# Retune of the second directly gathered token block in the PEER stage: block size, padded slots, scratch layout, and the sum back into the residual

A Trainium2 kernel in raw Bass, reviewed for correctness before it was run.

## The reference

~~~python
import jax, jax.numpy as jnp
from jax import lax
import numpy as np
D_MODEL = 2048
BATCH = 1
SEQ = 512
DEPTH = 1
PLE_DIM = 256
MLA_HEADS = 8
QK_NOPE = 128
QK_ROPE = 64
V_HEAD = 128
Q_LORA = 512
KV_LORA = 256
ROPE_THETA = 10000.0
Q_BLOCK = 128
SGU_GROUPS = 8
SGU_GROUP_DIM = 128
CHUNK = 128
MLA_WIDTH = MLA_HEADS * V_HEAD
SGU_WIDTH = SGU_GROUPS * SGU_GROUP_DIM
MIX_WIDTH = MLA_WIDTH + SGU_WIDTH
OFF_CKV = Q_LORA
OFF_KR = Q_LORA + KV_LORA
OFF_U = OFF_KR + QK_ROPE
OFF_V = OFF_U + SGU_WIDTH
IN_COLS = OFF_V + SGU_WIDTH
PEER_HEADS = 8
PEER_KEYS = 128
PEER_QDIM = 256
PEER_TOPK = 16
N_EXPERTS = PEER_KEYS * PEER_KEYS
EPS = 1e-6
kernel_name = "hymba_mla_sgu_peer_ple_block"
def rmsnorm(x, g):
    xf = x.astype(jnp.float32)
    y = xf * lax.rsqrt(jnp.mean(xf * xf, axis=-1, keepdims=True) + EPS)
    return (y * g.astype(jnp.float32)).astype(x.dtype)
def layernorm(x, g, b):
    xf = x.astype(jnp.float32)
    mu = jnp.mean(xf, axis=-1, keepdims=True)
    xc = xf - mu
    y = xc * lax.rsqrt(jnp.mean(xc * xc, axis=-1, keepdims=True) + EPS)
    return (y * g.astype(jnp.float32) + b.astype(jnp.float32)).astype(x.dtype)
def rope(x, pos):
    half = x.shape[-1] // 2
    freqs = ROPE_THETA ** (-jnp.arange(half, dtype=jnp.float32) / half)
    ang = pos.astype(jnp.float32)[..., None] * freqs
    cos = jnp.cos(ang)[:, :, None, :]
    sin = jnp.sin(ang)[:, :, None, :]
    xf = x.astype(jnp.float32)
    x1, x2 = xf[..., :half], xf[..., half:]
    out = jnp.concatenate([x1 * cos - x2 * sin, x2 * cos + x1 * sin], axis=-1)
    return out.astype(x.dtype)
def causal_block_attention(q, k, v):
    B, S, H, Dq = q.shape
    nb = S // Q_BLOCK
    scale = Dq ** -0.5
    qb = jnp.moveaxis(q.reshape(B, nb, Q_BLOCK, H, Dq), 1, 0)
    k_pos = jnp.arange(S)
    def one(args):
        q_blk, start = args
        s = jnp.einsum('bqhd,bkhd->bhqk', q_blk, k, preferred_element_type=jnp.float32) * scale
        q_pos = start + jnp.arange(Q_BLOCK)
        mask = k_pos[None, :] <= q_pos[:, None]
        s = jnp.where(mask[None, None], s, -jnp.inf)
        pr = jax.nn.softmax(s, axis=-1)
        return jnp.einsum('bhqk,bkhd->bqhd', pr.astype(v.dtype), v)
    starts = jnp.arange(nb) * Q_BLOCK
    out = lax.map(one, (qb, starts))
    return jnp.moveaxis(out, 0, 1).reshape(B, S, H, v.shape[-1])
def mla(c_q, c_kv, k_r, pos, g_cq, w_uq, g_ckv, w_ukv):
    B, S, _ = c_q.shape
    q = (rmsnorm(c_q, g_cq) @ w_uq).reshape(B, S, MLA_HEADS, QK_NOPE + QK_ROPE)
    kv = (rmsnorm(c_kv, g_ckv) @ w_ukv).reshape(B, S, MLA_HEADS, QK_NOPE + V_HEAD)
    q_nope, q_rope = q[..., :QK_NOPE], rope(q[..., QK_NOPE:], pos)
    k_nope, v = kv[..., :QK_NOPE], kv[..., QK_NOPE:]
    k_rope = rope(k_r[:, :, None, :], pos)
    q = jnp.concatenate([q_nope, q_rope], axis=-1)
    k = jnp.concatenate([k_nope, jnp.broadcast_to(k_rope, (B, S, MLA_HEADS, QK_ROPE))], axis=-1)
    o = causal_block_attention(q, k, v)
    return o.reshape(B, S, MLA_WIDTH)
def chunked_sgu(u, v, g_ln, b_ln, w_s, b_s):
    B, S, _ = u.shape
    nc = S // CHUNK
    u = jax.nn.gelu(u).reshape(B, nc, CHUNK, SGU_GROUPS, SGU_GROUP_DIM)
    v = layernorm(jax.nn.gelu(v).reshape(B, S, SGU_GROUPS, SGU_GROUP_DIM), g_ln, b_ln)
    v = v.reshape(B, nc, CHUNK, SGU_GROUPS, SGU_GROUP_DIM)
    w = w_s * jnp.tril(jnp.ones((CHUNK, CHUNK), dtype=w_s.dtype))[None]
    mixed = jnp.einsum('gts,bcsgd->bctgd', w, v) + jnp.transpose(b_s)[None, None, :, :, None]
    return (u * mixed).reshape(B, S, SGU_WIDTH)
def peer(a, w_q, k1, k2, u_exp, v_exp):
    B, S, D = a.shape
    half = PEER_QDIM // 2
    q = (a @ w_q).reshape(B, S, PEER_HEADS, PEER_QDIM)
    s1 = jnp.einsum('bshd,hnd->bshn', q[..., :half], k1, preferred_element_type=jnp.float32)
    s2 = jnp.einsum('bshd,hnd->bshn', q[..., half:], k2, preferred_element_type=jnp.float32)
    t1, i1 = lax.top_k(s1, PEER_TOPK)
    t2, i2 = lax.top_k(s2, PEER_TOPK)
    cand = (t1[..., :, None] + t2[..., None, :]).reshape(B, S, PEER_HEADS, PEER_TOPK * PEER_TOPK)
    cand_idx = (i1[..., :, None] * PEER_KEYS + i2[..., None, :]).reshape(B, S, PEER_HEADS, PEER_TOPK * PEER_TOPK)
    top, sel = lax.top_k(cand, PEER_TOPK)
    experts = jnp.take_along_axis(cand_idx, sel, axis=-1)
    gates = jax.nn.softmax(top, axis=-1)
    nc = S // CHUNK
    def to_chunks(t):
        return jnp.moveaxis(t.reshape((B, nc, CHUNK) + t.shape[2:]), 1, 0)
    def one(args):
        a_c, e_c, g_c = args
        u_sel = jnp.take(u_exp, e_c, axis=0)
        h = jnp.einsum('bthkd,btd->bthk', u_sel, a_c, preferred_element_type=jnp.float32)
        w = (g_c * jax.nn.gelu(h)).astype(a_c.dtype)
        v_sel = jnp.take(v_exp, e_c, axis=0)
        return jnp.einsum('bthk,bthkd->btd', w, v_sel)
    out = lax.map(one, (to_chunks(a), to_chunks(experts), to_chunks(gates)))
    return jnp.moveaxis(out, 0, 1).reshape(B, S, D)
def setup_inputs(seed: int = 0) -> dict:
    key = jax.random.key(seed)
    ks = iter(jax.random.split(key, 40))
    def nrm(shape, scale):
        return jax.random.normal(next(ks), shape, dtype=jnp.float32) * scale
    def gain(shape):
        return 1.0 + nrm(shape, 0.02)
    L = DEPTH
    x = nrm((BATCH, SEQ, D_MODEL), 1.0)
    p = nrm((DEPTH, BATCH, SEQ, PLE_DIM), 1.0)
    positions = (jax.random.randint(next(ks), (BATCH, 1), 0, 4096, dtype=jnp.int32)
                 + jnp.arange(SEQ, dtype=jnp.int32)[None, :])
    return {
        "x": x,
        "p": p,
        "positions": positions,
        "g_mix": gain((L, D_MODEL)),
        "w_in": nrm((L, D_MODEL, IN_COLS), D_MODEL ** -0.5),
        "g_cq": gain((L, Q_LORA)),
        "w_uq": nrm((L, Q_LORA, MLA_HEADS * (QK_NOPE + QK_ROPE)), Q_LORA ** -0.5),
        "g_ckv": gain((L, KV_LORA)),
        "w_ukv": nrm((L, KV_LORA, MLA_HEADS * (QK_NOPE + V_HEAD)), KV_LORA ** -0.5),
        "g_ln_sgu": gain((L, SGU_GROUPS, SGU_GROUP_DIM)),
        "b_ln_sgu": nrm((L, SGU_GROUPS, SGU_GROUP_DIM), 0.02),
        "w_sgu": nrm((L, SGU_GROUPS, CHUNK, CHUNK), CHUNK ** -0.5),
        "b_sgu": gain((L, SGU_GROUPS, CHUNK)),
        "g_out_attn": gain((L, MLA_WIDTH)),
        "g_out_sgu": gain((L, SGU_WIDTH)),
        "w_out": nrm((L, MIX_WIDTH, D_MODEL), MIX_WIDTH ** -0.5),
        "g_ffn": gain((L, D_MODEL)),
        "w_peer_q": nrm((L, D_MODEL, PEER_HEADS * PEER_QDIM), D_MODEL ** -0.5),
        "peer_k1": nrm((L, PEER_HEADS, PEER_KEYS, PEER_QDIM // 2), (PEER_QDIM // 2) ** -0.5),
        "peer_k2": nrm((L, PEER_HEADS, PEER_KEYS, PEER_QDIM // 2), (PEER_QDIM // 2) ** -0.5),
        "peer_u": nrm((L, N_EXPERTS, D_MODEL), D_MODEL ** -0.5),
        "peer_v": nrm((L, N_EXPERTS, D_MODEL), PEER_HEADS ** -0.5),
        "g_ple": gain((L, D_MODEL)),
        "w_ple_gate": nrm((L, D_MODEL, D_MODEL), D_MODEL ** -0.5),
        "w_ple_proj": nrm((L, PLE_DIM, D_MODEL), PLE_DIM ** -0.5),
        "g_final": gain((D_MODEL,)),
    }
def reference(x, p, positions, g_mix, w_in, g_cq, w_uq, g_ckv, w_ukv, g_ln_sgu, b_ln_sgu,
              w_sgu, b_sgu, g_out_attn, g_out_sgu, w_out, g_ffn, w_peer_q, peer_k1, peer_k2,
              peer_u, peer_v, g_ple, w_ple_gate, w_ple_proj, g_final):
    h = x
    for i in range(DEPTH):
        z = rmsnorm(h, g_mix[i]) @ w_in[i]
        c_q = z[..., :OFF_CKV]
        c_kv = z[..., OFF_CKV:OFF_KR]
        k_r = z[..., OFF_KR:OFF_U]
        u = z[..., OFF_U:OFF_V]
        v = z[..., OFF_V:]
        o_attn = rmsnorm(mla(c_q, c_kv, k_r, positions, g_cq[i], w_uq[i], g_ckv[i], w_ukv[i]),
                         g_out_attn[i])
        o_sgu = rmsnorm(chunked_sgu(u, v, g_ln_sgu[i], b_ln_sgu[i], w_sgu[i], b_sgu[i]),
                        g_out_sgu[i])
        h = h + jnp.concatenate([o_attn, o_sgu], axis=-1) @ w_out[i]
        h = h + peer(rmsnorm(h, g_ffn[i]), w_peer_q[i], peer_k1[i], peer_k2[i], peer_u[i], peer_v[i])
        gate = jax.nn.sigmoid(rmsnorm(h, g_ple[i]) @ w_ple_gate[i])
        h = h + gate * (p[i] @ w_ple_proj[i])
    return rmsnorm(h, g_final)
_drawn_inputs = setup_inputs
def setup_inputs(seed=0):
    import zlib
    import numpy as np
    out = dict(_drawn_inputs(seed))
    spreads = {}
    factors = {'g_cq': 3.633,
     'g_ckv': 2.765,
     'g_ln_sgu': 23.554,
     'b_ln_sgu': 25.01,
     'b_sgu': 16.718,
     'g_out_attn': 10.805,
     'g_out_sgu': 11.006,
     'g_ffn': 10.756,
     'g_ple': 64.0,
     'g_final': 7.494}
    for name, (base, spread) in spreads.items():
        noise = np.random.default_rng([zlib.crc32(name.encode()), seed]).standard_normal(out[name].shape)
        drawn = base * np.exp(spread * noise) if base else spread * noise
        out[name] = __import__('jax').numpy.asarray(drawn.astype(out[name].dtype))
    for name, factor in factors.items():
        out[name] = (out[name] * factor).astype(out[name].dtype)
    return out
~~~

## The kernel before

This version passed the check below.

Parts that the change does not touch are left out, as marked.

~~~python
import math
import concourse.bass as bass
from concourse import mybir
from contextlib import ExitStack, contextmanager
P = 128
T = 512
NT = T // P
D = 2048
KD = D // P
HEADS = 8
ROPE_D = 64
QL, KVL = 512, 256
KQ, KKV = QL // P, KVL // P
SGU_TILES = 8
TOPK = 16
KEYS = 128
EPS = 1e-6
BT = 32
TA = T - P
TD = TA - BT
NTD = NT - 1
SETS = P // BT
A_PICKS = HEADS * TOPK
B_PICKS = A_PICKS // SETS
PICKS = A_PICKS + B_PICKS
GROUP = 8
NGROUPS = KEYS // GROUP
BACK = [0, 1, 2, 3]
WIDE = 2048 // GROUP
HEAD_U = 4
ROUTE_U = HEAD_U * HEADS
ADDS_FIRST = 164
FIRST_PICK, LAST_PICK = ROUTE_U + 4, KEYS - GROUP - 2
U_PICKS, LATE = 64, 4
FIRST_SLOT = 2
def u_step(c):
# ... lines 37 to 42 left out
ROW_AT, ROW_USED, ROW_TURN = [], [], []
# ... lines 44 to 48 left out
WARM = 14
SGU_ORDER = [4, 5, 6, 7, 0, 1, 2, 3]
SCALE = float(128 + ROPE_D) ** -0.5
PI = math.pi
PI_BELOW = 3.1415925
# ... lines 54 to 60 left out
ROUND = 12582912.0
STREAM = [("v", [1, 1, 1, 4] * 2), ("c", [1] * 7), ("u", [1] * 8), ("uq", [4] * 3), ("ukv", [8] * 2),
# ... lines 63 to 65 left out
CUM = {-2: 0, -1: 0}
# ... lines 67 to 72 left out
NSLOTS = _n
# ... lines 74 to 76 left out
RAW_PREV, RAW_LANDED = [], []
# ... lines 78 to 81 left out
RAW_LATE = RAW_LANDED[S0["proj"]] - (8 * S0["proj"] + 16)
GAINS = {}
# ... lines 84 to 87 left out
NGAINS = _c
# ... lines 89 to 104 left out
def trunk_layer(nc, a, stream, out, gates_dram, pre_dram):
    F, R, U32, I32 = mybir.dt.float32, mybir.dt.float32r, mybir.dt.uint32, mybir.dt.int32
    ACT = mybir.ActivationFunctionType
    ALU = mybir.AluOpType
    AX = mybir.AxisListType.X
    base = (nc.sbuf_base + 31) // 32 * 32
    KB = 1024
# ... lines 112 to 142 left out
    ACT_AT = [W0, W0 + 24 * KB]
# ... lines 144 to 181 left out
    sq = [at(f"sq{i}", [T], F, C0 + (4 + 2 * i) * KB) for i in range(2)]
    gates_r = at("gates_r", [NT, P], F, C0)
    idx_d = at("idx_d", [NTD, P], U32, C0 + 2 * KB)
    idx_s = at("idx_s", [P], U32, C0 + 2 * KB + 1536)
    pre_in = [at(f"pre_in{i}", [TD], F, C0 + 2 * KB * i) for i in range(2)]
    gate_in = [at(f"gate_in{i}", [TD], F, C0 + 4 * KB + 1536 * i) for i in range(2)]
    ut = [at(f"ut{i}", [TD], F, C0 + 7 * KB + 1536 * i) for i in range(2)]
    ssum = at("ssum", [T], F, C0 + 8 * KB)
    rstd = at("rstd", [T], F, C0 + 10 * KB)
    ident = at("ident", [P], F, C0 + 12 * KB)
    iota = at("iota", [TOPK], F, C0 + 12 * KB + 512)
    idx_b = at("idx_b", [B_PICKS], U32, C0 + 12 * KB + 576)
    gates_b = at("gates_b", [B_PICKS], F, C0 + 14 * KB + 1472)
    dots_b = at("dots_b", [B_PICKS], F, C0 + 12 * KB + 704)
    pick_wb = at("pick_wb", [B_PICKS], F, C0 + 14 * KB + 1600)
    sel = at("sel", [BT], F, C0 + 14 * KB + 1728)
    identR = at("identR", [P], R, C0 + 13 * KB)
    causalR = at("causalR", [P], R, C0 + 13 * KB + 512)
    dots = at("dots", [P], F, C0 + 13 * KB)
    pick_w = at("pick_w", [P], F, C0 + 13 * KB + 512)
    ones = at("ones", [P], F, C0 + 14 * KB)
    gains = at("gains", [NGAINS], F, C0 + 14 * KB + 512)
    smax = at("smax", [32], F, C0 + 14 * KB + 864)
    nbias = at("nbias", [32], F, C0 + 14 * KB + 992)
    rsum = at("rsum", [32], F, C0 + 14 * KB + 1120)
    rinv = at("rinv", [32], F, C0 + 14 * KB + 1248)
    idx_e = at("idx_e", [P], U32, C0 + 14 * KB + 864)
    held = at("held", [1], F, C0 + 14 * KB + 1376)
# ... lines 210 to 213 left out
    with ctx:
        ps = ctx.enter_context(nc.psum_tensor("ps", [P, 8, 512], F))
        def sem(name):
            return ctx.enter_context(nc.semaphore(name))
# ... lines 218 to 250 left out
            sem("pq_copied"), sem("ps_done"), sem("tops_done"), sem("gate_sub"), sem("gate_exp"), sem("routed"))
        zeros_set = sem("zeros_set")
        gates_zeroed = [sem(f"gates_zeroed{i}") for i in range(2)]
        gates_added = [sem(f"gates_added{i}") for i in range(2)]
        gates_loaded = [sem(f"gates_loaded{i}") for i in range(2)]
        gelu_done, act_gated, act_whi, act_wlo, h_acc, h_seeded = (
            sem("gelu_done"), sem("act_gated"), sem("act_whi"), sem("act_wlo"), sem("h_acc"), sem("h_seeded"))
        gain_row_loaded, tok_done_h, tok_copied, a_tok_ready = (
            sem("gain_row_loaded"), sem("tok_done_h"), sem("tok_copied"), sem("a_tok_ready"))
        row_landed = [sem(f"row_landed{i}") for i in range(5)]
        v_row_landed = [sem(f"v_row_landed{i}") for i in range(2)]
        dot_done, dot_gelu, pick_weighed, pick_done = sem("dot_done"), sem("dot_gelu"), sem("pick_weighed"), sem("pick_done")
        b_loaded, rep_ready, b_tok_done, b_tok_early, b_tok_ready = (
            sem("b_loaded"), sem("rep_ready"), sem("b_tok_done"), sem("b_tok_early"), sem("b_tok_ready"))
        sel_ready, b_sum_done, b_added = sem("sel_ready"), sem("b_sum_done"), sem("b_added")
        back_done, back_copied = sem("back_done"), sem("back_copied")
        p_loaded, p_hi, p_lo, proj_copied = sem("p_loaded"), sem("p_hi"), sem("p_lo"), sem("proj_copied")
        sig_done, h_gated = sem("sig_done"), sem("h_gated")
        row_summed, row_mean, row_root, row_diag, row_spread = (
            sem("row_summed"), sem("row_mean"), sem("row_root"), sem("row_diag"), sem("row_spread"))
        out_ready, out_stored = sem("out_ready"), sem("out_stored")
        block = ctx.enter_context(nc.Block())
        a_tok = ps[:, 0:4, :].rearrange("p b (c d) -> p (b c) d", c=4)
        def rstd_of(name):
            return {"cq": rstdL, "ckv": rstdL, "sgu": rstdB}.get(name, rstd)
        def head_rows(h):
# ... lines 277 to 279 left out
        N_SQ = {}
# ... lines 281 to 284 left out
        NORMS = {"mix": 0, "cq": 1, "ckv": 2, "sgu": 3, "attn": 4, "ffn": 4, "ple": 5, "final": 6}
        N_SC = {}
# ... lines 287 to 291 left out
        def _(sp):
            def load(n, src, parity):
                if isinstance(n, int):
                    sp.wait_ge(lo_ready, RAW_PREV[n] + 1)
                    parity = raw_at(n)
                else:
                    sp.wait_ge(lo_ready, n - 1)
                sp.dma_start(raw[parity][:, :], src).then_inc(raw_loaded[parity], 16)
            sp.dma_start(raw[0][:, 0:1024], stream["v"][0, :, 0:1024]).then_inc(first_loaded, 16)
            sp.dma_start(gains[:, :], a["gains"]).then_inc(gains_loaded, 16)
            for i in range(8):
                sp.dma_start(hT[:, 2 * i:2 * i + 2, :], a["x"][:, 2 * i:2 * i + 2, :]).then_inc(x_loaded[i], 16)
                if i == 0:
                    sp.dma_start(raw[0][:, 1024:2048], stream["v"][0, :, 1024:2048]).then_inc(raw_loaded[0], 16)
# ... lines 306 to 334 left out
            for c in range(KEYS - GROUP, KEYS):
                load(nu + c, stream["pu"][c, :, :], c % 2)
                if c == KEYS - GROUP:
                    for b in range(2):
                        sp.wait_ge(gates_added[b], 16 * NTD * TOPK * HEADS // 2)
                    sp.wait_ge(b_loaded, 32 * SETS)
                load_chunk(c - KEYS + GROUP, c % 2)
            def load_value(v):
# ... lines 343 to 372 left out
            with sp.Fori(0, 8) as i:
                for j in range(2):
                    load(S0["gate"] + 2 * i + j, stream["gate"][2 * i + j, :, :], j)
            for half in range(2):
                t = slice(256 * half, 256 * half + 256)
                for i in range(4):
                    sp.wait_ge(out_ready, 16 * half + 4 * i + 4)
                    sp.dma_start(out[:, 4 * i:4 * i + 4, t], hT[:, 4 * i:4 * i + 4, t]).then_inc(out_stored, 16)
            sp.wait_ge(out_stored, 16 * 8)
        @block.gpsimd
        def _(pool):
            nc.gpsimd.memset(ones[:, :], 1.0).then_inc(ones_ready, 1)
            nc.gpsimd.memset(rstd[:, 0:P], 0.0).then_inc(pool_step, 1)
            pool.wait_ge(pool_step, 1)
            nc.gpsimd.affine_select(out=rstd[:, 0:P], in_=rstd[:, 0:P], compare_op=ALU.is_ge, fill=-1e30,
                                    base=0, pattern=[[-1, P]], channel_multiplier=1).then_inc(causal_built, 1)
            for dst, src in ((ident[:, :], a["consts"][:, 0:128]), (iota[:, :], a["consts"][:, 128:128 + TOPK])):
                pool.dma_start(dst, src).then_inc(consts_loaded, 16)
            pool.dma_start(tok_base[:, :], a["consts"][:, 386:390]).then_inc(consts_loaded, 16)
            pool.wait_ge(act_lo, 8)
            pool.dma_start(wsT[:, :, :], a["ws"]).then_inc(rows_loaded, 16)
            pool.dma_start(sgu_rows[:, :, :, :].rearrange("p a b c -> p (a b c)"),
                           a["rows"].partition_broadcast(P)).then_inc(rows_loaded, 16)
            pool.wait_ge(rows_loaded, 32)
            nc.gpsimd.affine_select(out=wsT[:, :, :], in_=wsT[:, :, :], compare_op=ALU.is_ge, fill=0.0,
# ... lines 398 to 401 left out
            pool.dma_start(freq[:, :], a["consts"][:, 384:386]).then_inc(perm_loaded, 16)
            nc.gpsimd.memset(zeros[:, :], 0.0).then_inc(zeros_set, 1)
            pool.wait_ge(zeros_set, 1)
            blank = gates_dram.rearrange("(p r) t -> p (r t)", p=P)
            fills = -(-KEYS * TD // 2048)
            for i in range(fills):
# ... lines 408 to 410 left out
                pool.dma_start(blank[:, 2048 * i:2048 * i + w].rearrange("p (a b) -> p a b", b=256),
                               zeros[:, :].unsqueeze(1).to_broadcast([P, w // 256, 256])).then_inc(gates_zeroed[i % 2], 16)
                if i == 11:
                    pool.wait_ge(v_ready, 4)
# ... lines 415 to 420 left out
            for i in (3, 0, 1, 2):
                if i == 0:
                    pool.wait_ge(score_done, HEADS * NT)
                pool.dma_start(hT[:, 4 * i:4 * i + 4, :], a["x"][:, 4 * i:4 * i + 4, :]).then_inc(x_again, 16)
            pool.wait_ge(act_lo, N_SC["ffn"])
            pool.wait_ge(attn_lo, HEADS)
# ... lines 427 to 429 left out
            def add_gates(n):
                h, r = divmod(n, NTD * TOPK)
                t, k = divmod(r, TOPK)
                if r == 0:
                    pool.wait_ge(routed, h + 1)
                    if h >= 1:
                        pool.wait_ge(gates_added[(h - 1) % 2], 16 * NTD * TOPK * ((h + 1) // 2))
                c = h * TOPK + k
                m = min(P, TD - t * P)
                pool.indirect_dma_start(
                    out=gates_flat, out_offset=bass.IndirectOffsetOnAxis(ap=idx_d[0:m, t, c:c + 1], axis=0),
                    in_=gates_r[0:m, t, c:c + 1], in_offset=None, compute_op=ALU.add).then_inc(gates_added[h % 2], 16)
            added = ADDS_FIRST
            for n in range(added):
# ... lines 444 to 453 left out
            def gather_u(j):
                if j == U_PICKS:
                    pool.wait_ge(b_tok_ready, 1)
                if j == A_PICKS:
                    pool.wait_ge(b_loaded, 32 * SETS)
                if ROW_USED[j] >= 0:
                    pool.wait_ge(dot_done, ROW_USED[j] + 1)
# ... lines 461 to 469 left out
            def apply_gates(c, b):
                pool.wait_ge(pre_loaded[b], (c - b) * 8 + 16)
                pool.wait_ge(gates_loaded[b], (c - b) * 8 + 16)
                nc.gpsimd.tensor_tensor(pre_in[b][:, :], pre_in[b][:, :], gate_in[b][:, :], ALU.mult).then_inc(act_gated, 1)
            for j in range(U_PICKS - LATE + 1):
                gather(j)
# ... lines 476 to 497 left out
        def _(act):
            A = nc.scalar.activation
# ... lines 500 to 631 left out
            ITEMS = HEADS * NT
# ... lines 633 to 662 left out
            def mixed_square(i, j):
                act.wait_ge(h_mixed, 2 * i + j + 1)
                act.wait_ge(sq_added, N_SQ["ffn"] - 1 + 2 * i + j)
                A(sq[j][:, :], hT[:, 2 * i + j, :], ACT.Square).then_inc(sq_ready, 1)
            mixed_square(0, 0)
            hi(S0["out"] + 2, 0, CUM[S0["out"]])
# ... lines 669 to 692 left out
            HS = 2 + HEAD_U
# ... lines 694 to 720 left out
            for r in range(4):
                act.wait_ge(b_tok_done, r + 1)
                A(b_early[:, 4 * r:4 * r + 4, TA:T], ps[:, r, :].rearrange("p (a b) -> p a b", a=4), ACT.Copy).then_inc(b_tok_early, 1)
            nu = S0["pu"] - ROUTE_U
            def u_beat(c, b, m, i):
                hi(nu + c + 1, 1 - b, CUM[m - 1] + 2 * i)
                gelu(c - 1, 1 - b)
                store_chunk(c - 1, 1 - b)
            def weight_hi(c, j, b, src):
                act.wait_ge(act_gated, c + 1)
                A(actH[b][:, j, 0:TD], src[:, :], ACT.Copy).then_inc(act_whi, 1)
            u_beat(ROUTE_U, 0, nu + ROUTE_U, 0)
            gate_exps(HEADS - 1)
            for r in range(4):
                act.wait_ge(tok_done_h, r + 1)
                A(hT[:, 4 * r:4 * r + 4, TA:T], ps[:, r, :].rearrange("p (a b) -> p a b", a=4), ACT.Copy).then_inc(tok_copied, 1)
            u_beat(ROUTE_U + 1, 1, nu + ROUTE_U + 1, 0)
            def weigh_pick(j):
                act.wait_ge(dot_done, j + 1)
                if j < A_PICKS:
                    d, w, g = dots[:, j:j + 1], pick_w[:, j:j + 1], gates_r[:, NTD, j:j + 1]
                else:
                    i = j - A_PICKS
                    d, w, g = dots_b[:, i:i + 1], pick_wb[:, i:i + 1], gates_b[:, i:i + 1]
                A(d, d, ACT.Gelu_apprx_tanh).then_inc(dot_gelu, 1)
                act.wait_ge(dot_gelu, j + 1)
                if j == A_PICKS:
                    act.wait_ge(b_loaded, 32 * SETS)
                A(w, d, ACT.Copy, scale=g).then_inc(pick_weighed, 1)
            at_b = TD - (NTD - 1) * P
            def bring_set(i):
                dst = slice(i * BT, (i + 1) * BT)
                src = slice(i * B_PICKS, (i + 1) * B_PICKS)
                act.dma_start(idx_b[dst, :], idx_e[at_b:P, src]).then_inc(b_loaded, 16)
                act.dma_start(gates_b[dst, :], gates_r[at_b:P, NTD - 1, src]).then_inc(b_loaded, 16)
            for c in range(ROUTE_U + 2, KEYS - GROUP):
                u_beat(c, c % 2, nu + c, 0)
                if c == ROUTE_U + 6:
                    act.wait_ge(routed, HEADS)
                if 0 <= c - ROUTE_U - 6 < SETS:
                    bring_set(c - ROUTE_U - 6)
                for o in range(u_step(c), u_step(c + 1)):
                    if o % 2 == 0:
                        weigh_pick(o // 2)
            for c in range(KEYS - GROUP, KEYS):
                u_beat(c, c % 2, nu + c, 0)
                weight_hi(c - KEYS + GROUP, c - KEYS + GROUP, 0, pre_in[c % 2])
# ... lines 768 to 771 left out
            def seed(v):
                k = v % KD
                act.wait_ge(h_acc, v - 3)
                A(ps[:, 4 + k % 4, 0:TD], hT[:, k, 0:TD], ACT.Copy).then_inc(h_seeded, 1)
            def unload(v):
                g, k = divmod(v, KD)
                act.wait_ge(tile_done, CUM[nv + GROUP * g + k // 2 - 1] + k % 2 + 1)
                act.wait_ge(h_acc, v)
                A(hT[:, k, 0:TD], ps[:, 4 + k % 4, 0:TD], ACT.Copy).then_inc(h_acc, 1)
            def turn(v):
                if KD <= v < KD * (NGROUPS - 1):
# ... lines 783 to 785 left out
            def v_beat(g, q, b, m, i, tail=False):
                hi(nv + GROUP * g + q + 1, (q + 1) % 2, CUM[m + q - 1] + 4 * GROUP * i)
                turn(KD * g + 2 * q - 1)
                if isinstance(g, int) and (g, q) == (0, 0):
                    gelu(KEYS - 1, 1)
                    store_chunk(KEYS - 1, 1)
                    act.wait_ge(b_tok_early, 4)
                    A(b_tok[:, :, :], b_early[:, :, TA:T], ACT.Copy).then_inc(b_tok_ready, 1)
                if not tail:
                    for o in range(v_step(g, q), v_step(g, q + 1)):
# ... lines 796 to 806 left out
            for q in range(GROUP):
                v_beat(g, q, 1, nv + GROUP * g, 0, tail=True)
                if q == 1:
                    for r in range(4):
                        act.wait_ge(back_done, r + 1)
                        A(hT[:, 4 * r:4 * r + 4, TA:T], ps[:, BACK[r], :].rearrange("p (a b) -> p a b", a=4),
                          ACT.Copy).then_inc(back_copied, 1)
                    act.wait_ge(back_copied, 4)
                if q == 5:
                    act.wait_ge(p_loaded, 16)
                    A(pH[:, :, :], pRaw[:, :, :], ACT.Copy).then_inc(p_hi, 1)
                if q == 2:
                    act.wait_ge(b_added, 1)
                for k in ((), (), (0, 1, 2, 3, 4))[q] if q < 3 else (2 * q - 1, 2 * q):
                    act.wait_ge(h_acc, 16 * g + k + 1)
                    square("ple", k, hT[:, k, :])
                    gain_hi("ple", k)
            act.wait_ge(h_acc, 16 * g + KD)
            square("ple", KD - 1, hT[:, KD - 1, :])
            gain_hi("ple", KD - 1)
            for s in range(2):
                n = S0["proj"] + s
                if s == 1:
                    root("ple")
                hi(n + 1, (n + 1) % 2, CUM[n - 1])
# ... lines 832 to 834 left out
            def gate_tile(i, j):
# ... lines 836 to 841 left out
                act.wait_ge(sq_added, N_SQ["final"] - 1 + 2 * i + j)
                A(sq[j][:, :], hT[:, 2 * i + j, :], ACT.Square).then_inc(sq_ready, 1)
            for j in range(2):
                gate_tile(0, j)
# ... lines 846 to 850 left out
            for half in range(2):
                t = slice(256 * half, 256 * half + 256)
                for j in range(2):
# ... lines 854 to 857 left out
                    act.wait_ge(sq_added, N_SQ["final"] - 1 + n)
                    A(sq[j][:, t], hT[:, 14 + j, t], ACT.Square).then_inc(sq_ready, 1)
                row_root_of(2 + half, slice(2 * half, 2 * half + 2))
        @block.vector
        def _(dve):
            V = nc.vector
# ... lines 864 to 866 left out
            def lo(n, parity):
                dve.wait_ge(hi_ready, n + 1)
                src = raw[raw_at(n) if isinstance(n, int) else parity]
                V.tensor_tensor(wL[parity][:, :], src[:, :], wH[parity][:, :].bitcast(F), ALU.subtract).then_inc(lo_ready, 1)
            def add_square(name, k, first=False, par=None):
                n = N_SQ[name] + k
                dve.wait_ge(sq_ready, n + 1)
# ... lines 874 to 878 left out
                else:
                    dve.wait_ge(sq_added, n)
                    V.tensor_tensor(ssum[:, :], ssum[:, :], s[:, :], ALU.add).then_inc(sq_added, 1)
            def mean_of(name, width, bank):
                dst = rstd_of(name)
                dve.wait_ge(sum_done, NORMS[name] + 1)
                V.tensor_scalar(dst[:, :], ps[:, bank, :], 1.0 / width, EPS, ALU.mult, ALU.add).then_inc(mean_ready, 1)
            def row_mean_of(n, width, bank, t):
                dve.wait_ge(row_summed, n)
                V.tensor_scalar(rtok[:, t], ps[:, bank, t], 1.0 / width, EPS, ALU.mult, ALU.add).then_inc(row_mean, 1)
            def row_inverse(n, t, diag=diag):
                dve.wait_ge(row_root, n)
# ... lines 891 to 893 left out
                V.tensor_tensor(diag[:, t, :], ident[:, :].unsqueeze(1).to_broadcast([P, count, P]),
                                rtok[:, t].unsqueeze(2).to_broadcast([P, count, P]), ALU.mult).then_inc(row_diag, 1)
            def inverse_root(name, width, bank):
                mean_of(name, width, bank)
                dst = rstd_of(name)
                dve.wait_ge(root_ready, NORMS[name] + 1)
                V.reciprocal(dst[:, :], dst[:, :]).then_inc(rstd_ready, 1)
                dve.wait_ge(rstd_ready, NORMS[name] + 1)
            def gain_lo(name, k):
# ... lines 903 to 1071 left out
            ITEMS = HEADS * NT
# ... lines 1073 to 1116 left out
            def residual(i, j, split=True):
# ... lines 1118 to 1123 left out
                dve.wait_ge(mix_summed, 2 * i + j + 1)
                V.tensor_tensor(hT[:, 2 * i + j, :], hT[:, 2 * i + j, :], tmp[j][:, :], ALU.add).then_inc(h_mixed, 1)
            residual(0, 0, split=False)
            add_square("ffn", 0, first=True)
# ... lines 1128 to 1141 left out
            HEAD_STEPS = 79
# ... lines 1143 to 1218 left out
            def route_head(h):
# ... lines 1220 to 1229 left out
                st.settle()
                st.did(V.reciprocal(gate_inv[:, :], gate_sum[:, :]))
                st.settle()
                V.tensor_tensor(gates_r[:, :, bass.ts(h, TOPK)], gate_e[:, :, :],
                                gate_inv[:, :].unsqueeze(2).to_broadcast([P, NT, TOPK]), ALU.mult).then_inc(routed, 1)
                dve.wait_ge(routed, h + 1)
            def scale_chunk(uc, b, tiles):
                dve.wait_ge(tile_done, tiles)
                if not (isinstance(uc, int) and uc < 2):
                    dve.wait_ge(pre_stored[b], (uc - b) * 8)
                V.tensor_tensor(ut[b][:, :], ps[:, 6 + b, 0:TD], rstd[:, 0:TD], ALU.mult).then_inc(chunk_scaled, 1)
            def spread_tokens():
                r4 = b_rep[:, :, :].rearrange("p k (r t) -> p k r t", t=BT)
                st.did(V.tensor_tensor(r4, hT[:, :, TD:TA].unsqueeze(2).to_broadcast([P, KD, SETS, BT]),
                                       gains[:, GAINS["ffn"]:GAINS["ffn"] + KD].unsqueeze(2).unsqueeze(3)
                                       .to_broadcast([P, KD, SETS, BT]), ALU.mult))
                V.tensor_reduce(sel[:, :], ident[:, :].rearrange("p (r t) -> p t r", t=BT), AX, ALU.add).then_inc(sel_ready, 1)
                st.settle()
                r3 = b_rep[:, :, :].rearrange("p k (r t) -> p (k r) t", t=BT)
                V.tensor_tensor(r3, r3, rstd[:, TD:TA].unsqueeze(1).to_broadcast([P, KD * SETS, BT]), ALU.mult).then_inc(rep_ready, 1)
            HS = 2 + HEAD_U
            def retrieve(h, b, i, m, first=False):
                n = S0["head"] + HS * h
                uc = HEAD_U * h
                at_n = lambda j: CUM[m + j] + 2 * HS * i
                if not first:
                    scale_chunk(uc - 1, 1, at_n(-1))
                lo(n + 1, 1)
                if first:
                    inverse_root("ffn", D, 4)
                else:
                    index_of(0)
# ... lines 1262 to 1292 left out
            index_of(0)
            scale_chunk(ROUTE_U, 0, CUM[nu + ROUTE_U])
            lo(nu + ROUTE_U + 2, 0)
            route_head(HEADS - 1)
            dve.wait_ge(gain_row_loaded, 16)
            dve.wait_ge(tok_copied, 4)
            V.scalar_tensor_tensor(a_tok, hT[:, :, TA:T], rtok[:, NTD:NTD + 1],
                                   gain_row[:, :].rearrange("p (a b) -> p a b", a=KD), ALU.mult, ALU.mult).then_inc(a_tok_ready, 1)
            dve.wait_ge(a_tok_ready, 1)
            def dot(j):
                dve.wait_ge(row_landed[ROW_AT[j]], 16 * ROW_TURN[j])
                if j == A_PICKS:
                    dve.wait_ge(b_tok_ready, 1)
                if j < A_PICKS:
                    act_of, d = a_tok, dots[:, j:j + 1]
                else:
                    act_of, d = b_tok[:, :, :], dots_b[:, j - A_PICKS:j - A_PICKS + 1]
                r3 = rows[ROW_AT[j]][:, 0, :].rearrange("p (a b) -> p a b", a=KD)
                V.scalar_tensor_tensor(r3, r3, 1.0, act_of, ALU.mult, ALU.mult, accum_out=d).then_inc(dot_done, 1)
            def add_row(j):
                dve.wait_ge(pick_weighed, j + 1)
                if j >= U_PICKS:
                    dve.wait_ge(v_row_landed[ROW_AT[j] - 3], 16 * ROW_TURN[j])
                if j >= 1:
                    dve.wait_ge(pick_done, j)
                v3 = rows[ROW_AT[j]][:, 1, :].rearrange("p (a b) -> p a b", a=KD)
                if j < A_PICKS:
                    V.scalar_tensor_tensor(hT[:, :, TA:T], v3, pick_w[:, j:j + 1], hT[:, :, TA:T],
                                           ALU.mult, ALU.add).then_inc(pick_done, 1)
                elif j == A_PICKS:
                    V.tensor_scalar(b_acc[:, :, :], v3, pick_wb[:, 0:1], None, ALU.mult).then_inc(pick_done, 1)
                else:
                    V.scalar_tensor_tensor(b_acc[:, :, :], v3, pick_wb[:, j - A_PICKS:j - A_PICKS + 1], b_acc[:, :, :],
                                           ALU.mult, ALU.add).then_inc(pick_done, 1)
            def pick_step(o):
                if o % 2 == 0:
                    dot(o // 2)
                else:
                    add_row(o // 2)
            def weight_lo(c, j, b, src):
                dve.wait_ge(act_whi, c + 1)
                V.tensor_tensor(actL[b][:, j, 0:TD], src[:, :], actH[b][:, j, 0:TD].bitcast(F), ALU.subtract).then_inc(act_wlo, 1)
            def accumulate(k, tiles):
                dve.wait_ge(tile_done, tiles)
                h = hT[:, k, 0:TD]
                V.tensor_tensor(h, h, ps[:, 4 + k % 4, 0:TD], ALU.add).then_inc(h_acc, 1)
            for c in range(ROUTE_U + 2, KEYS):
                scale_chunk(c - 1, (c - 1) % 2, CUM[nu + c - 1])
# ... lines 1341 to 1380 left out
            for q in range(GROUP):
                m = nv + GROUP * g + q
                if q >= 1:
                    accumulate(2 * q - 1, CUM[m - 1])
                lo(m + 1, (q + 1) % 2)
                if q == 6:
                    dve.wait_ge(p_hi, 1)
                    V.tensor_tensor(pL[:, :, :], pRaw[:, :, :], pH[:, :, :].bitcast(F), ALU.subtract).then_inc(p_lo, 1)
                if q == 0:
                    dve.wait_ge(h_acc, 16 * g)
                elif q >= 2:
                    if q == 2:
                        dve.wait_ge(b_sum_done, 1)
                        V.tensor_tensor(hT[:, :, TD:TA], hT[:, :, TD:TA],
                                        ps[:, BACK[0], 0:KD * BT].rearrange("p (k t) -> p k t", t=BT), ALU.add).then_inc(b_added, 1)
                        dve.wait_ge(b_added, 1)
                    for k in range(0 if q == 2 else 2 * q - 2, 2 * q):
                        square_split(k)
                accumulate(2 * q, CUM[m - 1] + 1)
            accumulate(15, CUM[nv + GROUP * NGROUPS - 1])
            square_split(14)
            square_split(15)
            lo(S0["proj"] + 1, 1)
            inverse_root("ple", D, 2)
            lo(S0["gate"], 0)
            dve.wait_ge(proj_copied, 16)
            def gated(i, j, first=False):
                lo(S0["gate"] + 2 * i + j + 1, (j + 1) % 2)
# ... lines 1409 to 1412 left out
                if not first and not (isinstance(i, int) and i == 0):
                    dve.wait_ge(h_gated, m - 1)
                V.tensor_tensor(tmp[j][:, :], ps[:, j, :], rstd[:, :], ALU.mult).then_inc(g_scaled, 1)
                dve.wait_ge(sig_done, m + 1)
                st.did(V.tensor_tensor(tmp[j][:, :], tmp[j][:, :], projT[:, m, :], ALU.mult))
                st.settle()
                V.tensor_tensor(hT[:, m, :], hT[:, m, :], tmp[j][:, :], ALU.add).then_inc(h_gated, 1)
                add_square("final", m, first=first, par=j)
            for j in range(2):
# ... lines 1422 to 1427 left out
            def half_scaled(half, j):
                t = slice(256 * half, 256 * half + 256)
                dve.wait_ge(tile_done, CUM[S0["gate"] + 13] + 2 * half + j + 1)
                dve.wait_ge(h_gated, 12 + 2 * half + j + 1)
                V.tensor_tensor(tmp[j][:, t], ps[:, 2 * half + j, t], rstd[:, t], ALU.mult).then_inc(g_scaled, 1)
            def half_gated(half, j):
                t = slice(256 * half, 256 * half + 256)
# ... lines 1435 to 1437 left out
                st.settle()
                V.tensor_tensor(hT[:, 14 + j, t], hT[:, 14 + j, t], tmp[j][:, t], ALU.add).then_inc(h_gated, 1)
            def half_square(half, j):
                t = slice(256 * half, 256 * half + 256)
                n = N_SQ["final"] + 14 + 2 * half + j
                dve.wait_ge(sq_ready, n + 1)
                dve.wait_ge(sq_added, n)
                V.tensor_tensor(ssum[:, t], ssum[:, t], sq[j][:, t], ALU.add).then_inc(sq_added, 1)
            def final(half, tiles):
                t = slice(256 * half, 256 * half + 256)
# ... lines 1448 to 1473 left out
        def _(pe):
# ... lines 1475 to 1479 left out
            def norm_sum(name, bank):
                pe.wait_ge(sq_added, N_SQ[name] + {"cq": 4, "ckv": 2, "sgu": 8, "attn": 8}.get(name, 16))
                mm(ps[:, bank, :], ones[:, :], ssum[:, :], start=True, stop=True).then_inc(sum_done, 1)
            def row_sums(name, count, bank, t):
                pe.wait_ge(sq_added, N_SQ[name] + count)
# ... lines 1485 to 1487 left out
            def row_spread_out(n, bank, t, diag=diag):
                pe.wait_ge(row_diag, n)
                mm(ps[:, bank, t.start * P:t.stop * P], ones[:, :], diag[:, t, :].rearrange("p t k -> p (t k)"),
                   start=True, stop=True).then_inc(row_spread, 1)
            def token_rms(n, bank):
                pe.wait_ge(rstd_ready, n)
                for t in range(NT):
                    ins = mm(ps[:, bank, t:t + 1], rstd[:, t * P:(t + 1) * P], ident[:, 0:1], start=True, stop=True)
                ins.then_inc(tok_done, 1)
            def tile(n, parity, bank, order=range(KD), waits=None, after=None, t=slice(0, T)):
                pe.wait_ge(lo_ready, n + 1)
                for j, k in enumerate(order):
                    if waits is not None:
                        pe.wait_ge(act_lo, waits + j + 1)
                    w = slice(k * P, (k + 1) * P)
# ... lines 1503 to 1506 left out
                ins.then_inc(tile_done, 1)
            def v_block(cb, waits=None):
                for s in range(4):
                    early = waits is not None and s == 0
                    if early:
                        pe.wait_ge(first_lo, 1)
# ... lines 1513 to 1617 left out
            ITEMS = HEADS * NT
# ... lines 1619 to 1704 left out
            HS = 2 + HEAD_U
            def head_slots(h, b, first=False, last=False):
                n = S0["head"] + HS * h
                for s in range(2):
                    if first:
                        pe.wait_ge(h_mixed, 15 + s)
                    else:
                        pe.wait_ge(pq_copied, 2 * h + s - 1)
                    tile(n + s, s, s, waits=N_SC["ffn"] if first and s == 0 else None)
                    if first:
                        norm_sum("ffn", 4) if s == 0 else token_rms(NORMS["ffn"] + 1, 5)
# ... lines 1716 to 1718 left out
                for s in range(1, HEAD_U):
                    if last and s == HEAD_U - 1:
                        pe.wait_ge(rep_ready, 1)
                        pe.wait_ge(pq_copied, 2 * HEADS)
                        pe.wait_ge(tops_done, HEADS - 1)
                        for k in range(KD):
                            ins = nc.tensor.transpose(ps[:, k // 4, (k % 4) * P:(k % 4 + 1) * P], b_rep[:, k, :], ident[:, :])
                            if k % 4 == 3:
                                ins.then_inc(b_tok_done, 1)
                    u_slot(n + 2 + s, s % 2, HEAD_U * h + s, s, first=first and s == 1)
            head_slots(0, 0, first=True)
# ... lines 1730 to 1736 left out
            for k in range(KD):
                if k % 4 == 0:
                    pe.wait_ge(b_tok_early, k // 4 + 1)
                ins = nc.tensor.transpose(ps[:, k // 4, (k % 4) * P:(k % 4 + 1) * P], hT[:, k, TA:T], ident[:, :])
                if k % 4 == 3:
# ... lines 1742 to 1772 left out
                    for q in range(GROUP):
                        g = 2 * i + 1 + b
                        v_slot(nv + GROUP * g + q, q % 2, g, q, 1 - b)
            for q in range(GROUP):
                v_slot(nv + GROUP * (NGROUPS - 1) + q, q % 2, NGROUPS - 1, q, 1)
                if q == 0:
                    pe.wait_ge(pick_done, PICKS)
                    for k in range(KD):
                        ins = nc.tensor.transpose(ps[:, BACK[k // 4], (k % 4) * P:(k % 4 + 1) * P], hT[:, k, TA:T], ident[:, :])
                        if k % 4 == 3:
                            ins.then_inc(back_done, 1)
                if q == 1:
                    pe.wait_ge(back_copied, 1)
                    pe.wait_ge(sel_ready, 1)
                    for k in range(KD):
                        ins = mm(ps[:, BACK[0], k * BT:(k + 1) * BT], b_acc[:, k, :], sel[:, :], start=True, stop=True)
                    ins.then_inc(b_sum_done, 1)
            pe.wait_ge(p_lo, 1)
            for s in range(2):
                n = S0["proj"] + s
                pe.wait_ge(lo_ready, n + 1)
                for m in range(8):
                    if s == 0 and m < 4:
                        pe.wait_ge(h_acc, 16 * NGROUPS - 3 + m)
                    else:
                        pe.wait_ge(proj_copied, 8 * s + m - 3)
                    for k in range(2):
                        w = slice(k * 1024 + m * P, k * 1024 + (m + 1) * P)
                        ins = three(ps[:, 4 + m % 4, :], wH[s][:, w], wL[s][:, w], pH[:, k, :], pL[:, k, :], k == 0, k == 1)
                    ins.then_inc(tile_done, 1)
                if s == 0:
                    pe.wait_ge(back_copied, 4)
                    norm_sum("ple", 2)
            pe.wait_ge(act_lo, N_SC["ple"] + KD)
# ... lines 1807 to 1829 left out
OUT_ORDER = list(range(12, 16)) + list(range(8, 12)) + list(range(8))
def kernel(**inputs):
# ... lines 1832 to 1881 left out
    consts[:, 384:386] = np.tile(np.power(np.float32(10000.0), exponent).astype(np.float32), 4)[:, None]
# ... lines 1883 to 1886 left out
    aps = {k: nc.dram_tensor(k, x.shape, mybir.dt.from_np(x.dtype), kind="ExternalInput").ap() for k, x in arrays.items()}
    stream = {k[2:]: x for k, x in aps.items() if k.startswith("s_")}
    gates = nc.dram_tensor("gates", (KEYS * KEYS, TD), mybir.dt.float32, kind="Internal").ap()
    out = nc.dram_tensor("out", (P, KD, T), mybir.dt.float32, kind="ExternalOutput").ap()
    pre = nc.dram_tensor("pre", (KEYS, P, TD), mybir.dt.float32, kind="Internal").ap()
# ... lines 1892 to 1895 left out
~~~

## The change

The change raises the block of tokens whose experts are gathered row by row from 32 to 42, so the dense expert sweep handles 342 columns instead of 352. Three replicas of 42 tokens fill 126 of the 128 slots, and each replica takes up to 43 of the 128 picks. The two spare slots and the one missing pick are padded with expert 0 and gate 0, and the two spare slots also with zero activations. The replica sum no longer fits one PSUM bank, so it is split over two, and the small scratch tensors are moved to make room.

~~~diff
--- before.py
+++ after.py
@@ -14,15 +14,16 @@
 SGU_TILES = 8
 TOPK = 16
 KEYS = 128
 EPS = 1e-6
-BT = 32
+BT = 42
 TA = T - P
 TD = TA - BT
 NTD = NT - 1
 SETS = P // BT
 A_PICKS = HEADS * TOPK
-B_PICKS = A_PICKS // SETS
+B_PICKS = -(-A_PICKS // SETS)
+SPAN = SETS * BT
 PICKS = A_PICKS + B_PICKS
 GROUP = 8
 NGROUPS = KEYS // GROUP
 BACK = [0, 1, 2, 3]
@@ -190,12 +191,13 @@
     rstd = at("rstd", [T], F, C0 + 10 * KB)
     ident = at("ident", [P], F, C0 + 12 * KB)
     iota = at("iota", [TOPK], F, C0 + 12 * KB + 512)
     idx_b = at("idx_b", [B_PICKS], U32, C0 + 12 * KB + 576)
-    gates_b = at("gates_b", [B_PICKS], F, C0 + 14 * KB + 1472)
-    dots_b = at("dots_b", [B_PICKS], F, C0 + 12 * KB + 704)
-    pick_wb = at("pick_wb", [B_PICKS], F, C0 + 14 * KB + 1600)
-    sel = at("sel", [BT], F, C0 + 14 * KB + 1728)
+    idx_b_clear = at("idx_b_clear", [B_PICKS], F, C0 + 12 * KB + 576)
+    gates_b = at("gates_b", [B_PICKS], F, C0 + 12 * KB + 768)
+    dots_b = at("dots_b", [B_PICKS], F, C0 + 14 * KB + 1472)
+    pick_wb = at("pick_wb", [B_PICKS], F, C0 + 14 * KB + 1664)
+    sel = at("sel", [BT], F, C0 + 14 * KB + 864)
     identR = at("identR", [P], R, C0 + 13 * KB)
     causalR = at("causalR", [P], R, C0 + 13 * KB + 512)
     dots = at("dots", [P], F, C0 + 13 * KB)
     pick_w = at("pick_w", [P], F, C0 + 13 * KB + 512)
@@ -259,10 +261,10 @@
             sem("gain_row_loaded"), sem("tok_done_h"), sem("tok_copied"), sem("a_tok_ready"))
         row_landed = [sem(f"row_landed{i}") for i in range(5)]
         v_row_landed = [sem(f"v_row_landed{i}") for i in range(2)]
         dot_done, dot_gelu, pick_weighed, pick_done = sem("dot_done"), sem("dot_gelu"), sem("pick_weighed"), sem("pick_done")
-        b_loaded, rep_ready, b_tok_done, b_tok_early, b_tok_ready = (
-            sem("b_loaded"), sem("rep_ready"), sem("b_tok_done"), sem("b_tok_early"), sem("b_tok_ready"))
+        b_cleared, b_loaded, rep_ready, b_tok_done, b_tok_early, b_tok_ready = (
+            sem("b_cleared"), sem("b_loaded"), sem("rep_ready"), sem("b_tok_done"), sem("b_tok_early"), sem("b_tok_ready"))
         sel_ready, b_sum_done, b_added = sem("sel_ready"), sem("b_sum_done"), sem("b_added")
         back_done, back_copied = sem("back_done"), sem("back_copied")
         p_loaded, p_hi, p_lo, proj_copied = sem("p_loaded"), sem("p_hi"), sem("p_lo"), sem("proj_copied")
         sig_done, h_gated = sem("sig_done"), sem("h_gated")
@@ -381,8 +383,10 @@
             sp.wait_ge(out_stored, 16 * 8)
         @block.gpsimd
         def _(pool):
             nc.gpsimd.memset(ones[:, :], 1.0).then_inc(ones_ready, 1)
+            nc.gpsimd.memset(idx_b_clear[:, :], 0.0).then_inc(b_cleared, 1)
+            nc.gpsimd.memset(gates_b[:, :], 0.0).then_inc(b_cleared, 1)
             nc.gpsimd.memset(rstd[:, 0:P], 0.0).then_inc(pool_step, 1)
             pool.wait_ge(pool_step, 1)
             nc.gpsimd.affine_select(out=rstd[:, 0:P], in_=rstd[:, 0:P], compare_op=ALU.is_ge, fill=-1e30,
                                     base=0, pattern=[[-1, P]], channel_multiplier=1).then_inc(causal_built, 1)
@@ -749,11 +753,14 @@
                 A(w, d, ACT.Copy, scale=g).then_inc(pick_weighed, 1)
             at_b = TD - (NTD - 1) * P
             def bring_set(i):
                 dst = slice(i * BT, (i + 1) * BT)
-                src = slice(i * B_PICKS, (i + 1) * B_PICKS)
-                act.dma_start(idx_b[dst, :], idx_e[at_b:P, src]).then_inc(b_loaded, 16)
-                act.dma_start(gates_b[dst, :], gates_r[at_b:P, NTD - 1, src]).then_inc(b_loaded, 16)
+                src = slice(i * B_PICKS, min((i + 1) * B_PICKS, A_PICKS))
+                n = src.stop - src.start
+                if i == 0:
+                    act.wait_ge(b_cleared, 2)
+                act.dma_start(idx_b[dst, 0:n], idx_e[at_b:P, src]).then_inc(b_loaded, 16)
+                act.dma_start(gates_b[dst, 0:n], gates_r[at_b:P, NTD - 1, src]).then_inc(b_loaded, 16)
             for c in range(ROUTE_U + 2, KEYS - GROUP):
                 u_beat(c, c % 2, nu + c, 0)
                 if c == ROUTE_U + 6:
                     act.wait_ge(routed, HEADS)
@@ -815,9 +822,9 @@
                 if q == 5:
                     act.wait_ge(p_loaded, 16)
                     A(pH[:, :, :], pRaw[:, :, :], ACT.Copy).then_inc(p_hi, 1)
                 if q == 2:
-                    act.wait_ge(b_added, 1)
+                    act.wait_ge(b_added, 2)
                 for k in ((), (), (0, 1, 2, 3, 4))[q] if q < 3 else (2 * q - 1, 2 * q):
                     act.wait_ge(h_acc, 16 * g + k + 1)
                     square("ple", k, hT[:, k, :])
                     gain_hi("ple", k)
@@ -1238,16 +1245,16 @@
                 if not (isinstance(uc, int) and uc < 2):
                     dve.wait_ge(pre_stored[b], (uc - b) * 8)
                 V.tensor_tensor(ut[b][:, :], ps[:, 6 + b, 0:TD], rstd[:, 0:TD], ALU.mult).then_inc(chunk_scaled, 1)
             def spread_tokens():
-                r4 = b_rep[:, :, :].rearrange("p k (r t) -> p k r t", t=BT)
+                r4 = b_rep[:, :, 0:SPAN].rearrange("p k (r t) -> p k r t", t=BT)
+                if SPAN < P:
+                    st.did(V.tensor_scalar(b_rep[:, :, SPAN:P], hT[:, :, TD:TD + P - SPAN], 0.0, None, ALU.mult))
                 st.did(V.tensor_tensor(r4, hT[:, :, TD:TA].unsqueeze(2).to_broadcast([P, KD, SETS, BT]),
                                        gains[:, GAINS["ffn"]:GAINS["ffn"] + KD].unsqueeze(2).unsqueeze(3)
                                        .to_broadcast([P, KD, SETS, BT]), ALU.mult))
-                V.tensor_reduce(sel[:, :], ident[:, :].rearrange("p (r t) -> p t r", t=BT), AX, ALU.add).then_inc(sel_ready, 1)
-                st.settle()
-                r3 = b_rep[:, :, :].rearrange("p k (r t) -> p (k r) t", t=BT)
-                V.tensor_tensor(r3, r3, rstd[:, TD:TA].unsqueeze(1).to_broadcast([P, KD * SETS, BT]), ALU.mult).then_inc(rep_ready, 1)
+                st.settle()
+                V.tensor_tensor(r4, r4, rstd[:, TD:TA].unsqueeze(1).unsqueeze(2).to_broadcast([P, KD, SETS, BT]), ALU.mult).then_inc(rep_ready, 1)
             HS = 2 + HEAD_U
             def retrieve(h, b, i, m, first=False):
                 n = S0["head"] + HS * h
                 uc = HEAD_U * h
@@ -1301,8 +1308,10 @@
             dve.wait_ge(a_tok_ready, 1)
             def dot(j):
                 dve.wait_ge(row_landed[ROW_AT[j]], 16 * ROW_TURN[j])
                 if j == A_PICKS:
+                    dve.wait_ge(b_loaded, 32 * SETS)
+                    V.tensor_reduce(sel[:, :], ident[:, 0:SPAN].rearrange("p (r t) -> p t r", t=BT), AX, ALU.add).then_inc(sel_ready, 1)
                     dve.wait_ge(b_tok_ready, 1)
                 if j < A_PICKS:
                     act_of, d = a_tok, dots[:, j:j + 1]
                 else:
@@ -1390,11 +1399,13 @@
                     dve.wait_ge(h_acc, 16 * g)
                 elif q >= 2:
                     if q == 2:
                         dve.wait_ge(b_sum_done, 1)
-                        V.tensor_tensor(hT[:, :, TD:TA], hT[:, :, TD:TA],
-                                        ps[:, BACK[0], 0:KD * BT].rearrange("p (k t) -> p k t", t=BT), ALU.add).then_inc(b_added, 1)
-                        dve.wait_ge(b_added, 1)
+                        for r in range(2):
+                            ks = slice(8 * r, 8 * r + 8)
+                            V.tensor_tensor(hT[:, ks, TD:TA], hT[:, ks, TD:TA],
+                                            ps[:, BACK[r], 0:8 * BT].rearrange("p (k t) -> p k t", t=BT), ALU.add).then_inc(b_added, 1)
+                        dve.wait_ge(b_added, 2)
                     for k in range(0 if q == 2 else 2 * q - 2, 2 * q):
                         square_split(k)
                 accumulate(2 * q, CUM[m - 1] + 1)
             accumulate(15, CUM[nv + GROUP * NGROUPS - 1])
@@ -1781,12 +1792,12 @@
                         ins = nc.tensor.transpose(ps[:, BACK[k // 4], (k % 4) * P:(k % 4 + 1) * P], hT[:, k, TA:T], ident[:, :])
                         if k % 4 == 3:
                             ins.then_inc(back_done, 1)
                 if q == 1:
-                    pe.wait_ge(back_copied, 1)
+                    pe.wait_ge(back_copied, 2)
                     pe.wait_ge(sel_ready, 1)
                     for k in range(KD):
-                        ins = mm(ps[:, BACK[0], k * BT:(k + 1) * BT], b_acc[:, k, :], sel[:, :], start=True, stop=True)
+                        ins = mm(ps[:, BACK[k // 8], k % 8 * BT:(k % 8 + 1) * BT], b_acc[:, k, :], sel[:, :], start=True, stop=True)
                     ins.then_inc(b_sum_done, 1)
             pe.wait_ge(p_lo, 1)
             for s in range(2):
                 n = S0["proj"] + s
~~~

## The check

The check is the build for the chip, then a run in the instruction-level simulator with its race detector on. The run must end, and the outputs must be finite and agree with the reference within bounds. The ways it can end:

A. it passes
B. a data race: two accesses to the same memory (SBUF, PSUM or DRAM) that nothing orders, a PSUM bank conflict among them
C. a semaphore race: a wait that different increments can meet, or an increment or clear that is not ordered with a wait and can change what the wait sees
D. deadlock or hang: instructions wait on each other for ever, whether the build finds the cycle, the simulator stops, or the run times out
E. NaN or inf turns up in an output or on the way
F. wrong values: finite, but they differ from the reference by more than the check allows
G. a read of memory that was never written or still holds another tile's data, or an access out of bounds
H. the build refuses the kernel: no space, an operand or instruction that the hardware rules do not allow, or a check of the builder such as low-precision accumulation
I. the chip stops the program with an error

## The review, before the run

**Derived sizes.** `SETS` = 128 // 42 = 3, `B_PICKS` = 43, `SPAN` = 126, `PICKS` = 171, `TD` = 342, and `at_b` = 86. The source rows `idx_e[at_b:P]` and `gates_r[at_b:P, NTD - 1]` are tokens 342 to 383, which is exactly `TD:TA`. Only DMAs start at partitions 86, 42 or 84, so no compute operand gets an odd start partition.

**Padding of indices and gates.** Sets 0 and 1 bring 43 columns and set 2 brings `n` = 42. Column 42 of partitions 84–125, and all of partitions 126–127, come from the two memsets. Zero as fp32 is also zero as uint32, so those slots gather row 0 with gate 0.

ACT waits `b_cleared, 2` before the first `bring_set` DMA. Pool and ACT read after `b_loaded, 32 * SETS` = 96, which is 3 sets × 2 DMAs × 16. The clear is therefore ordered before every reader and writer.

**Padding of activations.** `b_rep[:, :, 126:128]` is written as `hT * 0.0`, and `st.settle()` covers it before the multiply that raises `rep_ready`. All 128 columns that PE transposes are written and finite. The new in-place multiply on `r4` has three free dimensions, as the multiply before it already had.

**Scratch addresses.**
- `idx_b` takes 12 KB + 576..748 and `gates_b` takes 768..940, both short of `identR` at 13 KB.
- `dots_b` takes 14 KB + 1472..1644 and `pick_wb` takes 1664..1836. Both sit inside the old 1472..1856 span and are first written no earlier than the tensors they replace.
- `sel` takes 14 KB + 864..1032, on top of `idx_e` columns 0–41.

**`sel` over `idx_e`.** The shown readers of `idx_e` are the `bring_set` DMAs, and `dot(A_PICKS)` waits `b_loaded, 32 * SETS` before the reduce. Even if the A gathers used `idx_e`, picks 0–41 had landed before DVE reached dot 128, and picks below `U_PICKS` = 64 have no separate V-row wait. PE reads `sel` after `sel_ready`. Rows 126 and 127 of `ident[:, 0:SPAN]` are zero, so the pad slots add nothing.

**PSUM.** 8 × 42 = 336 columns fit a bank. PE overwrites banks 0 and 1 after `back_copied, 2`, which ACT raises in order for exactly those banks. ACT may still be reading banks 2 and 3, which are different banks. The Trainium skill's PSUM page makes bank × quadrant the unit to guard, and that holds here.

DVE reads both banks after `b_sum_done`, which sits on the last of the in-order matmuls. Both waiters on `b_added` now want 2, matching the two adds. Gate tiles reuse banks 0 and 1 only after `act_lo` counts that DVE raises later than its own `b_added` wait.

**Dense path.** The gate fill has 128 × 342 = 43776 columns, so 22 fills as before. The last is 768 wide and divides by 256. Indices stay below 16384 × 342 ≈ 5.6 million, exact in fp32. `add_gates` covers 86 rows of the third tile, and its DMA counts do not depend on `TD`. `ut`, `pre_in` and `gate_in` shrink. 342 is even and fits a bank.

**Pick schedule.** `PICKS` grows from 160 to 171. `ROW_AT`, the step functions and the Pool interleave are not shown. They must follow `PICKS`, since PE waits `pick_done, PICKS`. From pick 64 on, 214 steps remain for 120 beats, against 192 before, and nothing suggests a fixed cap.

**Least trusted place.** The early clear makes 12 KB + 576..940 live from the start of the kernel, and bytes 832..940 are newly claimed. A hidden overlay there would race or wipe the pads. Placing both cleared tensors in this gap between the long-lived `iota` and `identR` looks sound. The hidden step counter behind `st.did`, which gains one count, and the Pool schedule are the next risks.

A 0.78, B 0.05, C 0.01, D 0.05, E 0.01, F 0.04, G 0.03, H 0.02, I 0.01

Forecast: A

## The result

The version read memory that it had not written, or went out of bounds.

~~~text
RuntimeError: Attempt to read data for sbuf tensor idx_b_144 (id: 101) accessed memory that's potentially conflicting with
  - idx_b_clear_145 (line 114, 
~~~

## The repair

A later version passed the same check. Against the failing version:

~~~diff
--- before.py
+++ after.py
@@ -186,19 +186,18 @@
     idx_s = at("idx_s", [P], U32, C0 + 2 * KB + 1536)
     pre_in = [at(f"pre_in{i}", [TD], F, C0 + 2 * KB * i) for i in range(2)]
     gate_in = [at(f"gate_in{i}", [TD], F, C0 + 4 * KB + 1536 * i) for i in range(2)]
     ut = [at(f"ut{i}", [TD], F, C0 + 7 * KB + 1536 * i) for i in range(2)]
     ssum = at("ssum", [T], F, C0 + 8 * KB)
     rstd = at("rstd", [T], F, C0 + 10 * KB)
     ident = at("ident", [P], F, C0 + 12 * KB)
     iota = at("iota", [TOPK], F, C0 + 12 * KB + 512)
     idx_b = at("idx_b", [B_PICKS], U32, C0 + 12 * KB + 576)
-    idx_b_clear = at("idx_b_clear", [B_PICKS], F, C0 + 12 * KB + 576)
     gates_b = at("gates_b", [B_PICKS], F, C0 + 12 * KB + 768)
     dots_b = at("dots_b", [B_PICKS], F, C0 + 14 * KB + 1472)
     pick_wb = at("pick_wb", [B_PICKS], F, C0 + 14 * KB + 1664)
     sel = at("sel", [BT], F, C0 + 14 * KB + 864)
     identR = at("identR", [P], R, C0 + 13 * KB)
     causalR = at("causalR", [P], R, C0 + 13 * KB + 512)
     dots = at("dots", [P], F, C0 + 13 * KB)
     pick_w = at("pick_w", [P], F, C0 + 13 * KB + 512)
     ones = at("ones", [P], F, C0 + 14 * KB)
@@ -378,19 +377,19 @@
             for half in range(2):
                 t = slice(256 * half, 256 * half + 256)
                 for i in range(4):
                     sp.wait_ge(out_ready, 16 * half + 4 * i + 4)
                     sp.dma_start(out[:, 4 * i:4 * i + 4, t], hT[:, 4 * i:4 * i + 4, t]).then_inc(out_stored, 16)
             sp.wait_ge(out_stored, 16 * 8)
         @block.gpsimd
         def _(pool):
             nc.gpsimd.memset(ones[:, :], 1.0).then_inc(ones_ready, 1)
-            nc.gpsimd.memset(idx_b_clear[:, :], 0.0).then_inc(b_cleared, 1)
+            nc.gpsimd.memset(idx_b[:, :], 0).then_inc(b_cleared, 1)
             nc.gpsimd.memset(gates_b[:, :], 0.0).then_inc(b_cleared, 1)
             nc.gpsimd.memset(rstd[:, 0:P], 0.0).then_inc(pool_step, 1)
             pool.wait_ge(pool_step, 1)
             nc.gpsimd.affine_select(out=rstd[:, 0:P], in_=rstd[:, 0:P], compare_op=ALU.is_ge, fill=-1e30,
                                     base=0, pattern=[[-1, P]], channel_multiplier=1).then_inc(causal_built, 1)
             for dst, src in ((ident[:, :], a["consts"][:, 0:128]), (iota[:, :], a["consts"][:, 128:128 + TOPK])):
                 pool.dma_start(dst, src).then_inc(consts_loaded, 16)
             pool.dma_start(tok_base[:, :], a["consts"][:, 386:390]).then_inc(consts_loaded, 16)
             pool.wait_ge(act_lo, 8)
~~~

## Which parts matter

Each of these was run through the same check:

- only the part of the repair at lines 387 to 387 (from `nc.gpsimd.memset(idx_b_clear[:, :], 0.0).then_inc(b_cleared, 1)`) of the failing version: passed the check

## Why

**The fault.** The change declares two tensors over the same bytes:

`idx_b = at("idx_b", [B_PICKS], U32, C0 + 12 * KB + 576)`
`idx_b_clear = at("idx_b_clear", [B_PICKS], F, C0 + 12 * KB + 576)`

The padding zeros are written through the second name, by `nc.gpsimd.memset(idx_b_clear[:, :], 0.0).then_inc(b_cleared, 1)`. The gathers need them under the first. The simulator tracks which tensor last wrote each byte in SBUF and refuses an index read of bytes that still belong to another.

**The order of events.**

1. Pool's memset writes all 128 partitions × 43 columns as `idx_b_clear`. That is 5504 words.
2. ACT waits `b_cleared, 2`. Its three `bring_set` calls then write `idx_b[dst, 0:n]`. Sets 0 and 1 write 42 partitions × 43 columns each, and set 2 writes 42 × 42. The total is 3612 + 1764 = 5376 words.
3. The other 128 words are never written as `idx_b`. They are column 42 of partitions 84–125 (42 words) and all of partitions 126–127 (86 words).
4. From pick `A_PICKS` on, after `b_loaded, 32 * SETS`, the indices are read from `idx_b`. A read that covers a pad word meets bytes owned by `idx_b_clear`. The message names exactly this pair: a read of `idx_b_144` against `idx_b_clear_145`.

If the gather takes a whole 128-partition column, its first B pick already touches partitions 126–127. The gather's body is left out above and the message is cut off, so the evidence does not settle which read tripped. The part of the message that remains does not show it.

**Contrasts in the same code.** Before the change, `SETS * BT` was 4 × 32 = 128 and `B_PICKS` was 32, so the DMAs filled `idx_b` completely and no pad existed. `gates_b` has the same pad pattern now, but it is cleared under its own name. `sel` lies over `idx_e`, but the reduce writes every byte of `sel` before PE reads it. An overlay by itself is therefore accepted. What is refused, for an index tile in SBUF as here, is a read under one name of bytes last written under another.

**The repair.** The line that matters is `nc.gpsimd.memset(idx_b[:, :], 0).then_inc(b_cleared, 1)`. The pads are now written as `idx_b`, and the DMAs overwrite part of the same tensor. Run alone, this line passed the check. Removing the `idx_b_clear` declaration is only tidying: the one-line run kept it, unused, and passed.

The bytes do not change, because fp32 0.0 and uint32 0 are both all zero bits. The order does not change either, because the increment and the wait are the same. The repair thus corrects the ownership that the checker follows, and does not alter what memory holds.

The passing line changes both the tensor name and the literal, `0.0` to `0`. These were not run apart. The message is about conflicting tensors, so the name is the explanation it supports. The passing run also clears the rest of the change under this check: the two-bank sum, the new block size and the moved scratch.

## On a chip

Probably only the checker objects: the memset and the repair leave the same zero bits at the same address, and `b_cleared` and `b_loaded` order the clear, the DMAs and the gathers. The Trainium skill's SBUF page describes an operand as a start address with steps and counts, so a tensor's name has no place in it. No run on a chip is shown.

## The review in hindsight

The review forecast A and gave G 0.03. The step that went wrong is "Zero as fp32 is also zero as uint32, so those slots gather row 0 with gate 0." The statement is right about the bits. It assumed, without checking, that the simulator judges a read by bytes and order alone.

The review had already listed the exact pad words: "Column 42 of partitions 84–125, and all of partitions 126–127, come from the two memsets." One more question would have found the fault: under which tensor name was each of those words written? The diff shows `idx_b_clear` and `idx_b` at the same offset, a memset on the first, and DMAs on the second that stop at `0:n`.

The scratch list names `idx_b` and `gates_b` but leaves out `idx_b_clear`. The closing paragraph then looks for "A hidden overlay there", while the overlay that failed was printed in the change itself. The ordering, address, PSUM and count arguments were not contradicted by any run.

## What to carry to other kernels

When two tensors share bytes, check that every byte read under one name was last written under that same name, as well as that the write came first. Look hardest where one name clears the whole area and the other overwrites only part of it: the untouched pad still belongs to the first. Clear a padded buffer through the tensor that will be read; here that single line made the check pass.
